# A change to a kernel

A Trainium2 kernel in Tile. Each change is traced through the code before it is run; then its result is given, and at the end why.

## The inputs

From the reference program:

~~~python
D_MODEL = 1024
BATCH = 1
SEQ = 512
DEPTH = 2
DEC_BATCH = 1
DEC_SEQ = 256
PAST_LEN = 128
N_MIXERS = 2
N_FOURIER_LAYERS = (DEPTH + 1) // 2
N_GDN_LAYERS = DEPTH // 2
FNET_GROUP_DIM = 128
FNET_GROUPS = D_MODEL // FNET_GROUP_DIM
GDN_HEAD_DIM = 128
GDN_HEADS = D_MODEL // GDN_HEAD_DIM
GDN_QK_DIM = GDN_HEADS * GDN_HEAD_DIM
GDN_V_DIM = GDN_HEADS * GDN_HEAD_DIM
GDN_QKV_DIM = 2 * GDN_QK_DIM + GDN_V_DIM
GDN_PROJ_DIM = GDN_QKV_DIM + GDN_V_DIM + 4 * GDN_HEADS
CONV_K = 5
CHUNK = 64
FFN_DIM = ((8 * D_MODEL + 3 * 256 - 1) // (3 * 256)) * 256
EPS = 1e-6
kernel_name = 'hybrid_fnet_gdn_adaln_encoder'
_drawn_inputs = setup_inputs
def setup_inputs(seed: int = 0) -> dict:
    key = jax.random.key(seed)
    ks = jax.random.split(key, 24)
    D = D_MODEL
    def nrm(k, shape, scale):
        return jax.random.normal(k, shape, jnp.float32) * scale
    dt = jnp.exp(jax.random.uniform(ks[13], (N_GDN_LAYERS, 2, GDN_HEADS), jnp.float32,
                                    minval=math.log(1e-3), maxval=math.log(1e-1)))
    return {
        'x_prompt': nrm(ks[0], (BATCH, SEQ, D), 1.0),
        'x_sample': nrm(ks[1], (DEC_BATCH, DEC_SEQ, D), 1.0),
        'c_prompt': nrm(ks[2], (BATCH, D), 1.0),
        'c_sample': nrm(ks[3], (DEC_BATCH, D), 1.0),
        'ada_w': nrm(ks[4], (DEPTH, D, 6 * D), 0.5 * D ** -0.5),
        'ada_b': nrm(ks[5], (DEPTH, 6 * D), 0.02),
        'norm_mix_g': 1.0 + nrm(ks[6], (DEPTH, D), 0.02),
        'norm_ffn_g': 1.0 + nrm(ks[7], (DEPTH, D), 0.02),
        'fnet_w': nrm(ks[8], (N_FOURIER_LAYERS, D, D), D ** -0.5),
        'fnet_b': nrm(ks[9], (N_FOURIER_LAYERS, D), 0.02),
        'gdn_w_in': nrm(ks[10], (N_GDN_LAYERS, D, GDN_PROJ_DIM), D ** -0.5),
        'gdn_conv_w': nrm(ks[11], (N_GDN_LAYERS, CONV_K, GDN_QKV_DIM), CONV_K ** -0.5),
        'gdn_a_log': jnp.log(jax.random.uniform(ks[12], (N_GDN_LAYERS, 2, GDN_HEADS), jnp.float32,
                                                minval=1.0, maxval=16.0)),
        'gdn_dt_bias': dt + jnp.log(-jnp.expm1(-dt)),
        'gdn_norm_g': 1.0 + nrm(ks[14], (N_GDN_LAYERS, GDN_HEAD_DIM), 0.02),
        'gdn_w_out': nrm(ks[15], (N_GDN_LAYERS, GDN_V_DIM, D), GDN_V_DIM ** -0.5),
        'ffn_w_gu': nrm(ks[16], (DEPTH, D, 2 * FFN_DIM), D ** -0.5),
        'ffn_w_down': nrm(ks[17], (DEPTH, FFN_DIM, D), FFN_DIM ** -0.5),
        'final_ada_w': nrm(ks[18], (D, 2 * D), 0.5 * D ** -0.5),
        'final_ada_b': nrm(ks[19], (2 * D,), 0.02),
        'final_norm_g': 1.0 + nrm(ks[20], (D,), 0.02),
    }
def setup_inputs(seed=0):
    import zlib
    import numpy as np
    out = dict(_drawn_inputs(seed))
    spreads = {}
    factors = {'norm_mix_g': 7.861,
     'norm_ffn_g': 7.021,
     'fnet_b': 8.0,
     'gdn_norm_g': 25.971,
     'final_norm_g': 9.345,
     'final_ada_b': 2.966}
    for name, (base, spread) in spreads.items():
        noise = np.random.default_rng([zlib.crc32(name.encode()), seed]).standard_normal(out[name].shape)
        drawn = base * np.exp(spread * noise) if base else spread * noise
        out[name] = __import__('jax').numpy.asarray(drawn.astype(out[name].dtype))
    for name, factor in factors.items():
        out[name] = (out[name] * factor).astype(out[name].dtype)
    return out
~~~

## The kernel

This version passes the check below. Parts that the changes do not touch are left out, as marked.

~~~python
import heapq
import math
from contextlib import ExitStack
import numpy as np
import concourse.bass as bass
import concourse.tile as tile
from concourse import mybir
from concourse._compat import with_exitstack
F32 = mybir.dt.float32
F32R = mybir.dt.float32r
AF = mybir.ActivationFunctionType
ALU = mybir.AluOpType
AX = mybir.AxisListType
PSUM = bass.MemoryType.PSUM
DRAM = bass.MemoryType.DRAM
P = 128
D = 1024
KC = D // P
S0, S1 = 512, 256
T = S0 + S1
NT = T // P
SEGS = ((0, S0), (S0, S1))
FFN = 2816
HC = FFN // P
H = 8
EPS = 1e-6
PARTS = ((0, 5), (5, 5), (10, 4), (14, 4), (18, 4))
HT = T // 2
HK = KC // 2
NEV0, NEV1 = S0 // 4 + 1, S1 // 4 + 1
BASE = 16
AT1 = 4
AD = (2, 2)
LEVELS = (16, 32, 64)
UN = (P + 1) * P
LANES = NT * P // BASE
LSTEP = BASE * (P + 1)
NEGBIG = -1e30
HOPS = (1150.0, 1150.0, 1150.0, 1150.0, 1150.0, 1150.0, 1150.0, 2300.0)
PLACES = (16500.0, 19000.0, 24500.0, 27500.0, 33000.0)
SCAN = 35000.0
_TAB = {}
def _tables():
    cols = {}
    parts = []
    def add(name, a):
        cols[name] = (sum(p.shape[1] for p in parts), a.shape[1])
        parts.append(a.astype(np.float32))
# ... lines 49 to 79 left out
COLS = _TAB["cols"]
FCOLS = _TAB["fcols"]
GCOLS = _TAB["n"] - FCOLS
# ... lines 83 to 87 left out
):
    nc = tc.nc
    V, A_, G = nc.vector, nc.scalar, nc.gpsimd
    const = ctx.enter_context(tc.tile_pool(name="const", reuse_waits="tile", bufs=1))
    hpool = ctx.enter_context(tc.tile_pool(name="hpool", reuse_waits="tile", bufs=1))
    dram = ctx.enter_context(tc.tile_pool(name="dram", reuse_waits="tile", bufs=1, space=DRAM))
    ident = const.tile([P, P], F32, name="ident")
    nc.sync.dma_start(ident, ident_d)
    ones = const.tile([P, P], F32, name="ones")
    V.memset(ones, 1.0)
    eps = const.tile([P, 1], F32, name="eps")
    V.memset(eps, EPS)
    lnq = const.tile([P, 1], F32, name="lnq")
    V.memset(lnq, -0.5 * math.log(P))
    def mm(out, lhsT, rhs, start=True, stop=True, **kw):
        return nc.tensor.matmul(out, lhsT, rhs, start=start, stop=stop, **kw)
    def ln_exp_tables(after):
        with tc.issue_after(after.ins):
            return nc.scalar.preload_act_table_set("natural_log_exp_and_others")
    weights = {}
    def weight_pools(stack, stg, parts):
        for name, bufs in (("stg", stg), ("wh", parts), ("wl", parts)):
            weights[name] = stack.enter_context(tc.tile_pool(name="w" + name, reuse_waits="tile", bufs=bufs))
    def split_w(src):
        n = src.shape[1]
        wh = weights["wh"].tile([P, HK, P], F32R, name="wh")
        wl = weights["wl"].tile([P, HK, P], F32R, name="wl")
        with tc.high_priority():
            A_.copy(wh[:, :n], src)
            V.tensor_tensor(wl[:, :n], src, wh[:, :n].bitcast(F32), ALU.subtract)
        return wh, wl
    def fetch(w2d, k0, kc, m0):
        stg = weights["stg"].tile([P, KC, P], F32, name="stg")
        if m0 is None:
            nc.sync.dma_start(stg, w2d[k0 * P : (k0 + 1) * P, :].rearrange("p (k n) -> p k n", n=P))
        else:
            nc.sync.dma_start(stg[:, :kc, :], w2d[k0 * P : (k0 + kc) * P, m0 : m0 + P].rearrange("(k p) n -> p k n", p=P))
        return stg
    def load_block(w2d, k0, kc, m0):
        stg = fetch(w2d, k0, kc, m0)
        ah, al = [], []
        step = kc if kc <= HK else (kc + 1) // 2
        for a in range(0, kc, step):
            n = min(step, kc - a)
            wh, wl = split_w(stg[:, a : a + n])
            ah += [wh[:, k] for k in range(n)]
            al += [wl[:, k] for k in range(n)]
        return ah, al
    def bank(pool, g=None):
        if pool.name == "ppr1":
            return pool.tile([P, SEGS[g][1]], F32, name=f"pr{g}", bufs=2 - g)
        return pool.tile([P, 512], F32, name="pr")
    def passes(ps, w, ah, al, first=True, **kw):
        kc = len(ah)
        for k in range(kc):
            for n, (a, b) in enumerate(((w[0], ah), (w[0], al), (w[1], ah))):
                last = mm(ps, a[k], b[k], start=(first and k == 0 and n == 0), stop=(k == kc - 1 and n == 2), **kw)
            yield last
    def product(pool, w, ah, al, kc, tick=None):
        out = []
        for g, (lo, ln) in enumerate(SEGS):
            ps = bank(pool, g)[:, :ln]
            for last in passes(ps, w, [a[:, lo : lo + ln] for a in ah[:kc]], [a[:, lo : lo + ln] for a in al[:kc]]):
                if tick:
                    tick(ln * 3 * 0.421, last)
            out.append(ps)
        return out
    def split_to(ah, al, src, eng=None):
        A_.copy(ah, src)
        (eng or V).tensor_tensor(al, src, ah.bitcast(F32), ALU.subtract)
    hh = [hpool.tile([P, T], F32R, name=f"hh{c}") for c in range(KC)]
    hl = [hpool.tile([P, T], F32R, name=f"hl{c}") for c in range(KC)]
    modT = const.tile([P, 14, KC, 2], F32, name="modT")
    biasT = const.tile([P, 14 * KC], F32, name="biasT")
    gT = const.tile([P, 50], F32, name="gT")
    cwT = const.tile([P, 120], F32, name="cwT")
    csT = const.tile([P, KC, 32], F32, name="csT")
    amod = const.tile([P, 5, KC, 2], F32, name="amod")
    def setup(ps_sm, wk):
        c16 = wk.tile([16, P], F32, name="c16")
# ... lines 168 to 170 left out
        rows = wk.tile([P, P], F32, name="rows")
        nc.scalar.dma_start(rows[0:96, :], ada_b.rearrange("l (s p) -> (l s) p", p=P))
        nc.scalar.dma_start(rows[96:112, :], final_ada_b.rearrange("(s p) -> s p", p=P))
        rows2 = wk.tile([P, P], F32, name="rows2")
# ... lines 175 to 179 left out
        rows3 = wk.tile([P, P], F32, name="rows3")
        nc.scalar.dma_start(rows3[0:120, :], gdn_conv_w.rearrange("l d (s p) -> (l d s) p", p=P))
        V.memset(csT, 0.0)
        pt = ps_sm.tile([P, 512], F32, name="sm")
# ... lines 184 to 186 left out
    def setup_rows(ps_sm, rows, rows2, rows3):
        pt = ps_sm.tile([P, 512], F32, name="sm")
        nc.tensor.transpose(pt[:, 16 : 16 + 112], rows[:112, :], ident[:112, :112])
        nc.tensor.transpose(pt[:, 128 : 128 + 49], rows2[:49, :], ident[:49, :49])
        nc.tensor.transpose(pt[:, 256 : 256 + 120], rows3[:120, :], ident[:120, :120])
        V.tensor_copy(biasT, pt[:, 16 : 16 + 112])
        V.tensor_copy(gT[:, :49], pt[:, 128 : 128 + 49])
        V.tensor_copy(cwT, pt[:, 256 : 256 + 120])
    def ada_steps(s, ps_sm, apool, cuts):
        w2d, c0 = (ada_w[s // 6], (s % 6) * D) if s < 12 else (final_ada_w, (s - 12) * D)
        ps = ps_sm.tile([P, 512], F32, name="sm")
        step = D // cuts
        for k in range(KC):
            for u in range(cuts):
                at = apool.tile([P, step], F32, name="at")
# ... lines 202 to 207 left out
        av = weights["av"].tile([P, 256], F32, name="av")
        V.tensor_copy(av, ps[:, 0:256])
        yield
        pt = ps_sm.tile([P, 512], F32, name="sm")
# ... lines 212 to 220 left out
    def ada(*args):
        for s in args[0]:
            yield from ada_steps(s, *args[1:])
    def advance(gen, n=1000):
        for _ in range(n):
            if next(gen, gen) is gen:
                break
    SH, SC = (0, 3, 6, 9, 12), (1, 4, 7, 10, 13)
    GATE = (2, 5, 8, 11)
    GOFF = (0, 16, 8, 24, 32)
    def make_amod(n):
        V.scalar_tensor_tensor(amod[:, n], modT[:, SC[n]], 1.0,
                               gT[:, GOFF[n] : GOFF[n] + KC].unsqueeze(2).to_broadcast([P, KC, 2]), ALU.add, ALU.mult)
    def rms_scale(xs, psp, sqs, load, pairs=False):
        parts = []
        for c in range(KC):
# ... lines 237 to 244 left out
        rs = sqs()
        if load:
            ins = ln_exp_tables(ins)
        for g, (lo, ln) in enumerate(SEGS):
# ... lines 249 to 254 left out
        return rs
    def modulated(n, c, x, rs, t):
        for g, (lo, ln) in enumerate(SEGS):
            V.scalar_tensor_tensor(t[:, lo : lo + ln], x[:, lo : lo + ln], amod[:, n, c, g : g + 1], rs[:, lo : lo + ln],
                                   ALU.mult, ALU.mult)
        return t
    def norm_h(n, xs, psp, wk, load=True):
        make_amod(n)
        rs = rms_scale(xs, psp, lambda: wk.tile([P, T], F32, name="sq", bufs=4), load)
        for c in range(KC):
            t = modulated(n, c, xs[c], rs, wk.tile([P, T], F32, name="nt", bufs=2))
            for g, (lo, ln) in enumerate(SEGS):
                sh = modT[:, SH[n], c, g : g + 1]
                A_.activation(hh[c][:, lo : lo + ln], t[:, lo : lo + ln], AF.Identity, bias=sh)
                V.scalar_tensor_tensor(hl[c][:, lo : lo + ln], t[:, lo : lo + ln], sh, hh[c][:, lo : lo + ln].bitcast(F32),
                                       ALU.add, ALU.subtract)
    def norm_blocks(n, xs, psp, wk, ext, load=True, pairs=False):
        def scratch():
            return wk.tile([P, T], F32R, name="g").bitcast(F32)
        make_amod(n)
        rs = rms_scale(xs, psp, scratch, load, pairs)
        eh = hh + [ext.tile([P, T], F32R, name=f"eh{i}") for i in range(6)]
        el = hl + [ext.tile([P, T], F32R, name=f"el{i}") for i in range(6)]
        lo, hi = slice(0, HT), slice(HT, T)
        ts = []
        for c in range(HK):
            ts.append([])
            for b in range(2):
                t = modulated(n, c + b * HK, xs[c + b * HK], rs, scratch())
                ts[c].append(t)
                for g, (a, ln) in enumerate(SEGS):
                    A_.activation(t[:, a : a + ln], t[:, a : a + ln], AF.Identity, bias=modT[:, SH[n], c + b * HK, g : g + 1])
                if b == 0:
                    u, v = 12 + c // 2, slice((c % 2) * HT, (c % 2 + 1) * HT)
                    split_to(eh[u][:, v], el[u][:, v], t[:, lo], G)
                else:
                    split_to(eh[c], el[c], t)
        for c in range(HK):
            ta, tb = ts[c]
            t12, t34 = scratch(), scratch()
            V.tensor_tensor(t12[:, lo], ta[:, hi], ta[:, lo], ALU.subtract)
            G.tensor_tensor(t34[:, lo], tb[:, hi], ta[:, hi], ALU.subtract)
            V.tensor_tensor(t12[:, hi], tb[:, hi], t12[:, lo], ALU.subtract)
            G.tensor_tensor(t34[:, hi], tb[:, lo], t12[:, hi], ALU.subtract)
            split_to(eh[4 + c], el[4 + c], t12)
            split_to(eh[8 + c], el[8 + c], t34)
        def half(o, s):
            return [e[:, s] for e in eh[o : o + HK]], [e[:, s] for e in el[o : o + HK]]
        b11 = tuple([e[12 + c // 2][:, (c % 2) * HT : (c % 2 + 1) * HT] for c in range(HK)] for e in (eh, el))
        return {1: b11, 2: half(0, lo), 3: half(0, hi), 5: half(4, lo), 6: half(4, hi), 7: half(8, lo), 4: half(8, hi)}
    def gate_up(wgu, m, blocks, psp, wk):
        stg_g, stg_u = fetch(wgu, 0, KC, m * P), fetch(wgu, 0, KC, FFN + m * P)
        a11, a12, a21, a22 = stg_g[:, :HK], stg_g[:, HK:], stg_u[:, :HK], stg_u[:, HK:]
        def comb(eng, a, b, op):
            t = wk.tile([P, HK, P], F32, name="ws", bufs=4)
            with tc.high_priority():
                eng.tensor_tensor(t, a, b, op)
            return t
        s1 = comb(G, a21, a22, ALU.add)
        s3 = comb(G, a11, a21, ALU.subtract)
        left = {1: split_w(a11), 2: split_w(a12)}
        s2 = comb(V, s1, a11, ALU.subtract)
        left[6] = split_w(s2)
        left[7] = split_w(s3)
        left[5] = split_w(s1)
        left[4] = split_w(a22)
        left[3] = split_w(comb(V, a12, s2, ALU.subtract))
        def block(n, ps, first=True):
            wh, wl = left[n]
            for _ in passes(ps[:, :HT], ([wh[:, k] for k in range(HK)], [wl[:, k] for k in range(HK)]), *blocks[n], first, skip_group_check=True):
                pass
        def keep(ps, name):
            t = wk.tile([P, HT], F32, name=name)
            with tc.high_priority():
                A_.copy(t, ps[:, :HT])
            return t
        sg = wk.tile([P, T], F32, name="sg", bufs=2)
        up = wk.tile([P, T], F32, name="up")
        px, pw, py = bank(psp), bank(psp), bank(psp)
        block(1, px)
        m1 = keep(px, "m1")
        block(2, pw)
        V.tensor_tensor(sg[:, :HT], pw[:, :HT], m1, ALU.add)
        A_.activation(sg[:, :HT], sg[:, :HT], AF.Silu)
        block(6, px, False)
        u2 = keep(px, "u2")
        block(7, py)
        m7 = keep(py, "m7")
        block(5, px, False)
        u4 = keep(px, "u4")
        G.tensor_tensor(up[:, HT:], m7, u4, ALU.add)
        block(4, py, False)
        V.tensor_tensor(up[:, :HT], py[:, :HT], u2, ALU.add)
        block(3, px, False)
        silu = A_.activation(sg[:, HT:], px[:, :HT], AF.Silu)
        V.tensor_tensor(sg, sg, up, ALU.mult)
        return sg, silu
    def residual(x, ps, gate, m):
        for g, (lo, ln) in enumerate(SEGS):
            V.scalar_tensor_tensor(x[:, lo : lo + ln], ps[g], modT[:, gate, m, g : g + 1], x[:, lo : lo + ln],
                                   ALU.mult, ALU.add)
    def ffn(l, blocks, xs, psp, wk, gt, between=None, last=None, done=None):
        for c0, cn in PARTS:
            gh, gl = [], []
            for i in range(cn):
                sg, silu = gate_up(ffn_w_gu[l], c0 + i, blocks, psp, wk)
                ah, al = gt.tile([P, T], F32R, name="g"), gt.tile([P, T], F32R, name="g")
                split_to(ah, al, sg)
                gh.append(ah)
                gl.append(al)
                if between:
                    between(AD[0])
            if last and c0 + cn == HC:
                last(silu)
            for m in range(KC):
                po = product(psp, load_block(ffn_w_down[l], c0, cn, m * P), gh, gl, cn)
                residual(xs[m], po, GATE[2 * l + 1], m)
                if between:
                    between(AD[1])
                if done and c0 + cn == HC:
                    done(m)
    xd = dram.tile([KC, P, T], F32, name="xd")
    with ExitStack() as l0:
        weight_pools(l0, 3, 5)
        xpool = l0.enter_context(tc.tile_pool(name="xpool0", reuse_waits="tile", bufs=1))
        xs = [xpool.tile([P, T], F32, name=f"x{c}") for c in range(KC)]
        psm = l0.enter_context(tc.tile_pool(name="psm0", reuse_waits="tile", bufs=2, space=PSUM))
        weights["av"] = l0.enter_context(tc.tile_pool(name="avp", reuse_waits="tile", bufs=1))
        ap0 = l0.enter_context(ExitStack())
        apool = ap0.enter_context(tc.tile_pool(name="apool", reuse_waits="tile", bufs=4))
        with ExitStack() as fs:
            pbig = fs.enter_context(tc.tile_pool(name="pbig0", reuse_waits="tile", bufs=3, space=PSUM))
            fp = fs.enter_context(tc.tile_pool(name="fp", reuse_waits="tile", bufs=1))
            wk = fs.enter_context(tc.tile_pool(name="fwk", reuse_waits="tile", bufs=2))
            ld, *rows = setup(psm, wk)
            pairs = ((0, 2), (1, 3), (4, 5))
            xt = [fp.tile([P, D], F32, name="xt", bufs=8) for j in range(NT)]
            ftab = fp.tile([P, FCOLS], F32, name="ftab")
# ... lines 393 to 397 left out
            even = [fp.tile([P, D], F32, name=f"even{i}") for i in range(3)]
            odd = [fp.tile([P, D], F32, name=f"odd{i}") for i in range(3)]
            for i, (a, b) in enumerate(pairs):
                ss = wk.tile([P, 2], F32, name="ss")
                with tc.issue_after(ld.ins):
                    for n, j in enumerate((a, b)):
                        junk = wk.tile([P, D], F32, name="junk", bufs=1)
# ... lines 405 to 407 left out
                xb = wk.tile([P, D], F32, name="junk", bufs=1)
# ... lines 409 to 411 left out
            NC, NS = S0 // 2 + S1 // 2 + 2, S0 // 2 + S1 // 2 - 2
            pcs = []
            for c in range(KC):
                pt = pbig.tile([P, 1024], F32, name="big")
# ... lines 416 to 422 left out
            for c in range(KC):
                pcs.append(fp.tile([P, NC + NS], F32, name="xt", bufs=8))
                ps = pbig.tile([P, 1024], F32, name="big")
# ... lines 426 to 441 left out
            shs = fp.tile([P, KC, 2], F32, name="shs")
# ... lines 443 to 445 left out
            for c in range(KC):
# ... lines 447 to 452 left out
                pf = pbig.tile([P, 1024], F32, name="big")
# ... lines 454 to 457 left out
                cs_ = wk.tile([P, NC + NS], F32, name="cs_")
                A_.copy(cs_[:, NC:], pf[:, 512 : 512 + NS])
                A_.copy(cs_[:, :NC], pf[:, :NC])
                mx = wk.tile([P, T], F32, name="mx")
# ... lines 462 to 471 left out
        with ExitStack() as fs:
            fp = fs.enter_context(tc.tile_pool(name="fp2", reuse_waits="tile", bufs=1))
            ppr = fs.enter_context(tc.tile_pool(name="ppr0", reuse_waits="tile", bufs=6, space=PSUM))
            advance(ada((2,), psm, apool, 1))
            steps = ada((4, 3), psm, apool, 1)
            gb = fp.tile([P, KC, 2], F32, name="gb")
            V.tensor_tensor(gb, modT[:, 2], gT[:, 40:48].unsqueeze(2).to_broadcast([P, KC, 2]), ALU.mult)
            for m in range(KC):
                po = product(ppr, load_block(fnet_w[0], 0, KC, m * P), hh, hl, KC)
                for g, (lo, ln) in enumerate(SEGS):
                    A_.activation(xs[m][:, lo : lo + ln], xs[m][:, lo : lo + ln], AF.Identity, bias=gb[:, m, g : g + 1])
                residual(xs[m], po, 2, m)
                advance(steps, 3)
        ap0.close()
        with ExitStack() as fs:
            apool = fs.enter_context(tc.tile_pool(name="apool1", reuse_waits="tile", bufs=AT1))
            wk = fs.enter_context(tc.tile_pool(name="wk0", reuse_waits="tile", bufs=1))
            gt = fs.enter_context(tc.tile_pool(name="gt0", reuse_waits="tile", bufs=10))
            ext = fs.enter_context(tc.tile_pool(name="ext0", reuse_waits="tile", bufs=1))
            ppr = fs.enter_context(tc.tile_pool(name="ppr0b", reuse_waits="tile", bufs=6, space=PSUM))
            blocks = norm_blocks(1, xs, ppr, gt, ext)
            steps = ada((5, 7, 6, 8, 10, 9, 11, 13, 12), psm, apool, 2)
            ffn(0, blocks, xs, ppr, wk, gt, lambda n: advance(steps, n))
            advance(steps)
        with ExitStack() as fs:
            wk = fs.enter_context(tc.tile_pool(name="wk0n", reuse_waits="tile", bufs=1))
            ppr = fs.enter_context(tc.tile_pool(name="ppr0n", reuse_waits="tile", bufs=6, space=PSUM))
# ... lines 499 to 501 left out
    ogd = dram.tile([H, P, T], F32, name="ogd")
    xe = dram.tile([KC, P, T], F32, name="xe")
    gcd = dram.tile([NT * 16, P], F32, name="gcd")
    with ExitStack() as gs:
        weight_pools(gs, 2, 4)
        ga = gs.enter_context(tc.tile_pool(name="ga", reuse_waits="tile", bufs=1))
        gp = gs.enter_context(tc.tile_pool(name="gp", reuse_waits="tile", bufs=1))
        dgp = gs.enter_context(tc.tile_pool(name="dgp", reuse_waits="tile", bufs=2, space=DRAM))
        psm = gs.enter_context(tc.tile_pool(name="psm1", reuse_waits="tile", bufs=3, space=PSUM))
        pax = gs.enter_context(tc.tile_pool(name="pax1", reuse_waits="tile", bufs=2, space=PSUM))
        ppr = gs.enter_context(tc.tile_pool(name="ppr1", reuse_waits="tile", bufs=1, space=PSUM))
        win = gdn_w_in[0]
        gtab = gp.tile([P, GCOLS], F32, name="gtab")
        nc.sync.dma_start(gtab, tab_d[:, FCOLS:])
        def mask(name, n=1):
            o, w = COLS[name]
            o -= FCOLS
            m = gtab[:, o : o + w]
            return m if n == 1 else m.unsqueeze(1).to_broadcast([P, n, w])
        def work(name="wa", bufs=2):
            return ga.tile([P, T + 2], F32, name=name, bufs=bufs)
        al = gp.tile([P, 16], F32, name="al")
        nc.sync.dma_start(al, gdn_a_log[0].rearrange("a h -> (a h)").partition_broadcast(P))
        dtb = gp.tile([P, 16], F32, name="dtb")
# ... lines 526 to 530 left out
        for g, (lo, ln) in enumerate(SEGS):
            A_.copy(abT[:, lo : lo + ln], pab[g])
        abk = gp.tile([P, NT, 32], F32, name="uu")
        for j in range(NT):
            pt = psm.tile([P, 512], F32, name="sm")
# ... lines 536 to 538 left out
        lg = gp.tile([P, NT, 32], F32, name="rl")
        A_.activation(lg, abk, AF.Abs)
        A_.activation(lg, lg, AF.Exp, scale=-1.0)
        A_.activation(lg, lg, AF.Ln, bias=1.0)
        gg = gp.tile([P, NT, 16], F32, name="tmp")
        V.scalar_tensor_tensor(gg, abk[:, :, 0:16], 0.0, lg[:, :, 0:16], ALU.max, ALU.add)
        V.scalar_tensor_tensor(gg, gg, -1.0, al.unsqueeze(1).to_broadcast([P, NT, 16]), ALU.mult, ALU.mult)
        ngml = gp.tile([P, NT, 16], F32, name="ngml")
        V.scalar_tensor_tensor(ngml, abk[:, :, 16:32], 0.0, lg[:, :, 16:32], ALU.min, ALU.subtract)
        gc = gp.tile([P, NT, 16], F32, name="gc")
        pt = psm.tile([P, 512], F32, name="sm")
# ... lines 550 to 555 left out
        tot = gp.tile([P, NT, 16], F32, name="tot")
        V.tensor_copy(tot, pt[:, 96:192].rearrange("p (t h) -> p t h", h=16))
        kds = gp.tile([P, NT, 16], F32, name="kds")
# ... lines 559 to 561 left out
        neg = gp.tile([P, NT, 16], F32, name="neg")
        A_.activation(neg, gc, AF.Exp)
        V.tensor_scalar(neg, neg, -1.0, None, ALU.mult)
        pt = psm.tile([P, 512], F32, name="sm")
        nc.tensor.transpose(pt[:96, :P], gc.rearrange("p t h -> p (t h)"), ident)
        gcr = gp.tile([96, P], F32, name="xx", bufs=4)
# ... lines 568 to 570 left out
        def dram_full(t):
            return bass.AP(t.tensor, t.offset, [[P, P], [UN, NT], [1, P]])
        def dram_lanes(t):
            return bass.AP(t.tensor, t.offset, [[LSTEP, LANES], [P, BASE], [1, BASE]])
        solved = [dgp.tile([NT * UN], F32, name=f"solved{i}", bufs=1) for i in range(2)]
# ... lines 576 to 580 left out
        eye16 = gtab[:LANES, o16 : o16 + BASE * BASE]
        def silu_factor(e, src, eng):
            eng.tensor_scalar(e, src, -44.0, None, ALU.max)
            A_.activation(e, e, AF.Exp, scale=-1.0)
            A_.activation(e, e, AF.Ln, bias=1.0)
            A_.activation(e, e, AF.Exp, scale=-1.0)
        line = {"now": 0.0, "n": 0, "due": []}
        scanned = set()
        def at_time(t, fn):
            line["n"] += 1
            heapq.heappush(line["due"], (t, line["n"], fn))
        def run_next():
            t, _, fn = heapq.heappop(line["due"])
            with tc.issue_after(line["ins"]):
                fn()
        def tick(ns, ins):
            line["ins"] = ins.ins
            line["now"] += ns
            while line["due"] and line["due"][0][0] <= line["now"]:
                run_next()
        def drain():
            while line["due"]:
                line["now"] = max(line["now"], line["due"][0][0])
                run_next()
        def run(gen):
            def step():
                wait = next(gen, None)
                if wait is not None:
                    at_time(line["now"] + wait, step)
            return step
        pad = ga.tile([P, T + 6], F32, name="pad")
# ... lines 612 to 614 left out
        def conv_block(h, which, pool, tag, bufs):
# ... lines 616 to 629 left out
            out = pool.tile([P, T], F32, name=tag, bufs=bufs)
# ... lines 631 to 633 left out
        def feat_norm(src, scale, bias, pool, sq, rs):
            A_.activation(sq, src, AF.Square)
            for lo, ln in SEGS:
                ps = pool.tile([P, 512], F32, name="ax" if pool is pax else "sm")
                mm(ps[:, :ln], ones, sq[:, lo : lo + ln])
                A_.activation(rs[:, lo : lo + ln], ps[:, :ln], AF.Ln, bias=eps, scale=scale)
            A_.activation(rs, rs, AF.Exp, scale=-0.5, bias=bias)
            return rs
        def tiles6(ap):
            return ap.rearrange("p (t i) -> p t i", i=P)
        NB = 3
        def pairwise(lhs, rhs, done, transpose=False):
            for b0 in range(0, NT, NB):
                pt = pax.tile([P, 512], F32, name="ax")
                for i in range(NB):
                    sl = slice((b0 + i) * P, (b0 + i + 1) * P)
                    o = pt[:, i * P : (i + 1) * P]
                    if transpose:
                        nc.tensor.transpose(o, lhs[:, sl], ident)
                    else:
                        mm(o, lhs[:, sl], rhs[:, sl])
                done(b0, tiles6(pt[:, : NB * P]))
        def token_major(src, name):
            out = gp.tile([P, NT, P], F32, name=name, bufs=2)
            pairwise(src, None, lambda b0, ps: A_.copy(out[:, b0 : b0 + NB], ps), transpose=True)
            return out
        def both(ap, n=NT):
            return ap.unsqueeze(1).to_broadcast([P, 2, n, P])
        def prepare(h):
            def col(t, d, j):
                return t[:, j, d * 8 + h : d * 8 + h + 1]
            pm = gp.tile([P, 2, NT, P], F32, name="pm", bufs=2)
            for d in range(2):
                nc.sync.dma_start(pm[:, d], gcd_v[h, d].partition_broadcast(P))
            base = line["now"]
            kT = conv_block(h, 1, gp, "kT", 2)
            qd = gp.tile([P, 2, NT, P], F32, name="qd", bufs=2)
            A_.activation(qd, pm, AF.Exp)
            for d in range(2):
                G.affine_select(pm[:, d], pm[:, d], pattern=[[0, NT], [1 - 2 * d, P]], compare_op=ALU.is_ge, fill=NEGBIG,
                                base=0, channel_multiplier=2 * d - 1)
                for j in range(NT):
                    A_.activation(pm[:, d, j], pm[:, d, j], AF.Exp, bias=col(ngml, d, j))
            at = gp.tile([P, NT, P], F32, name="at", bufs=2)
            V.tensor_tensor(at, pm[:, 0], pm[:, 1], ALU.add)
            out = {"pm": pm, "qd": qd, "at": at, "kT": kT}
            def norm_k():
                rs = feat_norm(kT, 1.0, 0.0, pax, work()[:, :T], work("we")[:, :T])
                V.tensor_tensor(kT, kT, rs, ALU.mult)
            def chunk_kk():
                pairwise(kT, kT, lambda b0, ps: V.tensor_tensor(at[:, b0 : b0 + NB], ps, at[:, b0 : b0 + NB], ALU.mult))
                atd = dgp.tile([NT * UN], F32, name="atd")
                nc.sync.dma_start(dram_full(atd), at)
                out["cc"] = solve(h, atd)
                out["kk"] = token_major(kT, "kk")
            def norm_q():
                rs = feat_norm(qT, 1.0, lnq, pax, work()[:, :T], work("we")[:, :T])
                V.tensor_tensor(qT, qT, rs, ALU.mult)
                V.tensor_tensor(qd, qd, both(tiles6(qT)), ALU.mult)
            def chunk_kq():
                pairwise(kT, qT, lambda b0, ps: V.tensor_tensor(pm[:, :, b0 : b0 + NB], both(ps, NB), pm[:, :, b0 : b0 + NB], ALU.mult))
            def values():
                out["vk"] = token_major(vT, "vk")
            for t, fn in zip(PLACES, (norm_k, chunk_kk, norm_q, chunk_kq, values)):
                at_time(base + t, fn)
            at_time(base + SCAN, run(scan(h, out)))
            qT = conv_block(h, 0, ga, "qT", 1)
            vT = conv_block(h, 2, ga, "vT", 1)
            wb = load_block(win, 0, KC, 3 * D + h * P)
            pz = product(ppr, wb, hh, hl, KC, tick)
            e = work("we")[:, :T]
            zs = gp.tile([P, T], F32, name="zs", bufs=2)
            with tc.high_priority():
                for g, (lo, ln) in enumerate(SEGS):
                    A_.copy(zs[:, lo : lo + ln], pz[g])
            silu_factor(e, zs, G)
            V.tensor_tensor(zs, e, zs, ALU.mult)
            out["zs"] = zs
        def solve(h, atd):
            se = V
            uu = gp.tile([LANES, 2, BASE * BASE], F32, name="uu")
# ... lines 715 to 717 left out
            rl = gp.tile([LANES, 2, BASE * BASE], F32, name="rl")
            V.tensor_copy(rl, eye16.unsqueeze(1).to_broadcast([LANES, 2, BASE * BASE]))
            r4 = rl.rearrange("p d (a b) -> p d a b", b=BASE)
            tmp = gp.tile([LANES, BASE * BASE // 2], F32, name="tmp")
# ... lines 722 to 730 left out
            cc = gp.tile([P, NT, P], F32, name="cc", bufs=2)
            nc.sync.dma_start(cc, dram_full(solved[h % 2]))
            return cc
        def invert(h, at, cc):
            rr = gp.tile([P, 2, NT, P], F32, name="rr")
            halves = range(0, NT, NB)
            for lv in LEVELS:
                r1, r2, ps = {}, {}, {}
                for b0 in halves:
                    cm = cc[:, b0 : b0 + NB]
                    r1[b0] = gp.tile([P, NB, P], F32, name="r1", bufs=2)
                    r2[b0] = gp.tile([P, NB, P], F32, name="r2", bufs=2)
# ... lines 743 to 751 left out
                for b0 in halves:
                    pt = psm.tile([P, 512], F32, name="sm")
                    for i in range(NB):
                        nc.tensor.transpose(pt[:, i * P : (i + 1) * P], r1[b0][:, i], ident)
                    t1[b0] = gp.tile([P, NB, P], F32, name="t1", bufs=2)
# ... lines 757 to 759 left out
                for b0 in halves:
                    pt = psm.tile([P, 512], F32, name="sm")
                    for i in range(NB):
                        mm(pt[:, i * P : (i + 1) * P], at[:, b0 + i], t1[b0][:, i])
                    zz[b0] = gp.tile([P, NB, P], F32, name="r1", bufs=2)
                    V.tensor_tensor(zz[b0], tiles6(pt[:, : NB * P]), mask(f"L{lv}", NB), ALU.mult)
                yield HOPS[2]
                for b0 in halves:
                    cm = cc[:, b0 : b0 + NB]
                    pt = psm.tile([P, 512], F32, name="sm")
# ... lines 770 to 778 left out
        def scan(h, src):
            pm, qd, kT, kk = src["pm"], src["qd"], src["kT"], src["kk"]
            def col(t, d, j):
                return t[:, j, d * 8 + h : d * 8 + h + 1]
            rr = yield from invert(h, src["at"], src["cc"])
            vk, zs = src["vk"], src["zs"]
            st = gp.tile([P, 2, NT, P], F32, name="st")
            yy = gp.tile([P, 2, NT, P], F32, name="yy")
            orders = ((0, (0, 1, 2, 3)), (1, (3, 2, 1, 0)), (0, (4, 5)), (1, (5, 4)))
            for stp in range(4):
# ... lines 789 to 792 left out
                for d, od, j in live:
                    if stp == 0:
                        xx[d, j] = vk[:, j]
                    else:
                        pk = psm.tile([P, 512], F32, name="sm")
                        mm(pk[:, :P], kT[:, j * P : (j + 1) * P], st[:, d, j])
                        xx[d, j] = gp.tile([P, P], F32, name="xx", bufs=4)
                        V.scalar_tensor_tensor(xx[d, j], pk[:, :P], col(neg, d, j), vk[:, j], ALU.mult, ALU.add)
                yield HOPS[4]
                for d, od, j in live:
                    py = psm.tile([P, 512], F32, name="sm")
                    mm(py[:, :P], rr[:, d, j], xx[d, j])
                    if stp + 1 < len(od):
                        yk[d, j] = gp.tile([P, P], F32, name="yk", bufs=4)
# ... lines 807 to 810 left out
                for d, od, j in live:
# ... lines 812 to 814 left out
                    pu = psm.tile([P, 512], F32, name="sm")
# ... lines 816 to 822 left out
            ob = gp.tile([P, T], F32, name="ob")
            for b0 in range(0, NT, NB):
                po = psm.tile([P, 512], F32, name="sm")
# ... lines 826 to 835 left out
            sq = gp.tile([P, NT, P], F32, name="sqo").rearrange(flat)
            yield HOPS[7]
            rs = feat_norm(ob, 1.0 / P, 0.0, psm, sq, gp.tile([P, 2, NT, P], F32, name="rr")[:, 0].rearrange(flat))
            V.scalar_tensor_tensor(ob, ob, gT[:, 48:49], rs, ALU.mult, ALU.mult)
            V.tensor_tensor(zs, ob, zs, ALU.mult)
            nc.sync.dma_start(ogd[h], zs)
            scanned.add(h)
# ... lines 843 to 850 left out
        for m in range(KC):
            po = product(ppr, load_block(gdn_w_out[0], 0, H - 1, m * P), hh, hl, H - 1, tick)
            xm = work("we")[:, :T]
            nc.sync.dma_start(xm, xd[m])
            residual(xm, po, GATE[2], m)
            nc.sync.dma_start(xe[m], xm)
        drain()
    with ExitStack() as l1:
        weight_pools(l1, 3, 5)
        xpool = l1.enter_context(tc.tile_pool(name="xpool1", reuse_waits="tile", bufs=1))
        xs = [xpool.tile([P, T], F32, name=f"x{c}") for c in range(KC)]
        ppr = l1.enter_context(tc.tile_pool(name="ppr2", reuse_waits="tile", bufs=8, space=PSUM))
        for c in range(KC):
            nc.sync.dma_start(xs[c], xe[c])
        wk = l1.enter_context(tc.tile_pool(name="wk1", reuse_waits="tile", bufs=1))
        gt = l1.enter_context(tc.tile_pool(name="gt1", reuse_waits="tile", bufs=10))
        eps_ = l1.enter_context(ExitStack())
        ext = eps_.enter_context(tc.tile_pool(name="ext1", reuse_waits="tile", bufs=1))
        ob = gt.tile([P, T], F32R, name="g").bitcast(F32)
        nc.sync.dma_start(ob, ogd[H - 1])
        split_to(hh[H - 1], hl[H - 1], ob)
        wh, wl = load_block(gdn_w_out[0], H - 1, KC, None)
        for m in range(KC):
            po = product(ppr, (wh[m : m + 1], wl[m : m + 1]), hh[H - 1 :], hl[H - 1 :], 1)
            residual(xs[m], po, GATE[2], m)
        blocks = norm_blocks(3, xs, ppr, gt, ext, False, True)
        make_amod(4)
        end = {}
        def last(silu):
            eps_.close()
            fk = end["fk"] = l1.enter_context(tc.tile_pool(name="fk", reuse_waits="tile", bufs=1))
            end["load"] = ln_exp_tables(silu)
            shb = end["shb"] = fk.tile([P, 2, D], F32, name="shb")
# ... lines 884 to 889 left out
            end["y"] = [fk.tile([P, D], F32, name=f"y{j}") for j in range(NT)]
            end["acc"] = fk.tile([P, T], F32, name="acc")
        def finish(m):
            fk, y, acc = end["fk"], end["y"], end["acc"]
            dg = fk.tile([P, 2, P], F32, name="dg")
# ... lines 895 to 899 left out
            sq = acc if m == 0 else fk.tile([P, T], F32, name="sqf", bufs=2)
# ... lines 901 to 907 left out
        ps = bank(ppr)
        for j in range(NT):
            mm(ps[:, j : j + 1], acc[:, j * P : (j + 1) * P], ones[:, 0:1])
        rs = fk.tile([P, NT], F32, name="rsf")
# ... lines 912 to 922 left out
_INS = ['x_prompt', 'x_sample', 'c_prompt', 'c_sample', 'ada_w', 'ada_b', 'norm_mix_g', 'norm_ffn_g', 'fnet_w', 'fnet_b',
        'gdn_w_in', 'gdn_conv_w', 'gdn_a_log', 'gdn_dt_bias', 'gdn_norm_g', 'gdn_w_out', 'ffn_w_gu', 'ffn_w_down',
        'final_ada_w', 'final_ada_b', 'final_norm_g']
_OUTS = [((1, S0, D), 'float32'), ((1, S1, D), 'float32')]
def kernel(**inputs):
# ... lines 928 to 933 left out
    for name, a in host:
        arrays[f"in_{name}_dram"] = a
        args.append(nc.dram_tensor(f"in_{name}_dram", a.shape, mybir.dt.from_np(a.dtype), kind="ExternalInput").ap())
    for i, (shape, dtype) in enumerate(_OUTS):
        args.append(nc.dram_tensor(f"out_{i}_dram", shape, mybir.dt.from_np(np.dtype(dtype)), kind="ExternalOutput").ap())
# ... lines 939 to 943 left out
~~~

## The check

Each version is built for the chip and then run in the instruction-level simulator with its race detector on. The run must end, and the outputs must be finite and agree with the reference within bounds. A version can fail by a data race, a semaphore race, a deadlock, NaN or inf, wrong values, a read of memory that it has not written, or a refusal by the build. The simulator fills memory that was never written with NaN and refuses most reads of bytes that still belong to an earlier tile. Tile gives a tile its slot at its first write; tiles of one tag take their slots in the order in which the code first writes them, while other ready work may be reordered; a deadlock over slots is found when the kernel is built. The race detector takes semaphore waits and drains, with what follows from them, as order. Queue order serves between TensorE's matmuls and transposes, except in the row-tile case below; on another engine it does not order a compute instruction's write after an earlier compute instruction's read, whatever the distance. It also counts as data races, when nothing orders them, two engines on one PSUM bank and 32-partition quadrant, reads included; two matmuls from different row tiles of one tiling mode into one bank and quadrant; and two Pool instructions in which different Q7 cores both read or both write the same 16 partitions, the cores being counted from each operand's start partition. A wait on an engine's compute instruction covers its earlier compute instructions. Most reads of SBUF or PSUM bytes last written under another tensor's name are refused, padding included.

## Change 1, to the kernel above

~~~diff
--- before.py
+++ after.py
@@ -31,6 +31,10 @@
 BASE = 16
 AT1 = 4
 AD = (2, 2)
+WS = 2
+ST = 4
+M7 = 2
+WP = 5
 LEVELS = (16, 32, 64)
 UN = (P + 1) * P
 LANES = NT * P // BASE
@@ -280,10 +284,12 @@
         for c in range(HK):
             ts.append([])
             for b in range(2):
-                t = modulated(n, c + b * HK, xs[c + b * HK], rs, scratch())
+                t, m = scratch(), c + b * HK
+                V.tensor_tensor(t, xs[m], rs, ALU.mult)
                 ts[c].append(t)
                 for g, (a, ln) in enumerate(SEGS):
-                    A_.activation(t[:, a : a + ln], t[:, a : a + ln], AF.Identity, bias=modT[:, SH[n], c + b * HK, g : g + 1])
+                    A_.activation(t[:, a : a + ln], t[:, a : a + ln], AF.Identity, bias=modT[:, SH[n], m, g : g + 1],
+                                  scale=amod[:, n, m, g : g + 1])
                 if b == 0:
                     u, v = 12 + c // 2, slice((c % 2) * HT, (c % 2 + 1) * HT)
                     split_to(eh[u][:, v], el[u][:, v], t[:, lo], G)
@@ -302,53 +308,71 @@
             return [e[:, s] for e in eh[o : o + HK]], [e[:, s] for e in el[o : o + HK]]
         b11 = tuple([e[12 + c // 2][:, (c % 2) * HT : (c % 2 + 1) * HT] for c in range(HK)] for e in (eh, el))
         return {1: b11, 2: half(0, lo), 3: half(0, hi), 5: half(4, lo), 6: half(4, hi), 7: half(8, lo), 4: half(8, hi)}
-    def gate_up(wgu, m, blocks, psp, wk):
-        stg_g, stg_u = fetch(wgu, 0, KC, m * P), fetch(wgu, 0, KC, FFN + m * P)
-        a11, a12, a21, a22 = stg_g[:, :HK], stg_g[:, HK:], stg_u[:, :HK], stg_u[:, HK:]
-        def comb(eng, a, b, op):
-            t = wk.tile([P, HK, P], F32, name="ws", bufs=4)
+    def gate_up(wgu, ms, blocks, psp, wk):
+        def comb(eng, out, a, b, op):
             with tc.high_priority():
-                eng.tensor_tensor(t, a, b, op)
-            return t
-        s1 = comb(G, a21, a22, ALU.add)
-        s3 = comb(G, a11, a21, ALU.subtract)
-        left = {1: split_w(a11), 2: split_w(a12)}
-        s2 = comb(V, s1, a11, ALU.subtract)
-        left[6] = split_w(s2)
-        left[7] = split_w(s3)
-        left[5] = split_w(s1)
-        left[4] = split_w(a22)
-        left[3] = split_w(comb(V, a12, s2, ALU.subtract))
-        def block(n, ps, first=True):
-            wh, wl = left[n]
-            for _ in passes(ps[:, :HT], ([wh[:, k] for k in range(HK)], [wl[:, k] for k in range(HK)]), *blocks[n], first, skip_group_check=True):
+                eng.tensor_tensor(out, a, b, op)
+        def parts(src):
+            wh, wl = split_w(src)
+            return [wh[:, k] for k in range(HK)], [wl[:, k] for k in range(HK)]
+        def left(m):
+            stg_g, stg_u = fetch(wgu, 0, KC, m * P), fetch(wgu, 0, KC, FFN + m * P)
+            a11, a12, a21, a22 = stg_g[:, :HK], stg_g[:, HK:], stg_u[:, :HK], stg_u[:, HK:]
+            yield parts(a11)
+            yield parts(a12)
+            s1 = wk.tile([P, HK, P], F32, name="s1", bufs=WS)
+            comb(G, s1, a21, a22, ALU.add)
+            comb(G, a21, a11, a21, ALU.subtract)
+            comb(V, a11, s1, a11, ALU.subtract)
+            yield parts(a11)
+            yield parts(a21)
+            yield parts(s1)
+            yield parts(a22)
+            comb(V, a12, a12, a11, ALU.subtract)
+            yield parts(a12)
+        def keep(dst, ps):
+            with tc.high_priority():
+                A_.copy(dst, ps[:, :HT])
+        def run(jobs):
+            gens = [passes(ps[:, :HT], w, *blocks[n], first, skip_group_check=True) for n, w, ps, first in jobs]
+            for _ in zip(*gens):
                 pass
-        def keep(ps, name):
-            t = wk.tile([P, HT], F32, name=name)
-            with tc.high_priority():
-                A_.copy(t, ps[:, :HT])
-            return t
-        sg = wk.tile([P, T], F32, name="sg", bufs=2)
-        up = wk.tile([P, T], F32, name="up")
-        px, pw, py = bank(psp), bank(psp), bank(psp)
-        block(1, px)
-        m1 = keep(px, "m1")
-        block(2, pw)
-        V.tensor_tensor(sg[:, :HT], pw[:, :HT], m1, ALU.add)
-        A_.activation(sg[:, :HT], sg[:, :HT], AF.Silu)
-        block(6, px, False)
-        u2 = keep(px, "u2")
-        block(7, py)
-        m7 = keep(py, "m7")
-        block(5, px, False)
-        u4 = keep(px, "u4")
-        G.tensor_tensor(up[:, HT:], m7, u4, ALU.add)
-        block(4, py, False)
-        V.tensor_tensor(up[:, :HT], py[:, :HT], u2, ALU.add)
-        block(3, px, False)
-        silu = A_.activation(sg[:, HT:], px[:, :HT], AF.Silu)
-        V.tensor_tensor(sg, sg, up, ALU.mult)
-        return sg, silu
+        def step(ns):
+            jobs = []
+            for n, ps, first, then in ns:
+                for i in each:
+                    jobs.append(((n, next(lefts[i]), ps[i], first), then, i))
+            jobs.sort(key=lambda job: job[2])
+            if len(ms) > 1 and ns[0][0] in (1, 6):
+                run([job[0] for job in jobs])
+                for _, then, i in jobs:
+                    then(i)
+            else:
+                for job, then, i in jobs:
+                    run([job])
+                    then(i)
+        each = range(len(ms))
+        lefts = [left(m) for m in ms]
+        sg = [wk.tile([P, T], F32, name="sg", bufs=2) for _ in ms]
+        up = [wk.tile([P, T], F32, name="up", bufs=2) for _ in ms]
+        m7 = [wk.tile([P, HT], F32, name="m7", bufs=M7) for _ in ms]
+        px, pw, py = ([bank(psp) for _ in ms] for _ in range(3))
+        silu = []
+        def gate1(i):
+            V.tensor_tensor(sg[i][:, :HT], pw[i][:, :HT], sg[i][:, :HT], ALU.add)
+            A_.activation(sg[i][:, :HT], sg[i][:, :HT], AF.Silu)
+        def gate2(i):
+            silu.append(A_.activation(sg[i][:, HT:], px[i][:, :HT], AF.Silu))
+            V.tensor_tensor(sg[i], sg[i], up[i], ALU.mult)
+        def up2(i):
+            keep(up[i][:, HT:], px[i])
+            G.tensor_tensor(up[i][:, HT:], m7[i], up[i][:, HT:], ALU.add)
+        step(((1, px, True, lambda i: keep(sg[i][:, :HT], px[i])), (2, pw, True, gate1)))
+        step(((6, px, False, lambda i: keep(up[i][:, :HT], px[i])), (7, py, True, lambda i: keep(m7[i], py[i]))))
+        step(((5, px, False, up2),
+              (4, py, False, lambda i: V.tensor_tensor(up[i][:, :HT], py[i][:, :HT], up[i][:, :HT], ALU.add))))
+        step(((3, px, False, gate2),))
+        return sg, silu[-1]
     def residual(x, ps, gate, m):
         for g, (lo, ln) in enumerate(SEGS):
             V.scalar_tensor_tensor(x[:, lo : lo + ln], ps[g], modT[:, gate, m, g : g + 1], x[:, lo : lo + ln],
@@ -356,8 +380,9 @@
     def ffn(l, blocks, xs, psp, wk, gt, between=None, last=None, done=None):
         for c0, cn in PARTS:
             gh, gl = [], []
-            for i in range(cn):
-                sg, silu = gate_up(ffn_w_gu[l], c0 + i, blocks, psp, wk)
+            for ms in [(0, 1), *((m,) for m in range(2, cn))] if c0 == 0 else [(c0 + i,) for i in range(cn)]:
+              sgs, silu = gate_up(ffn_w_gu[l], ms, blocks, psp, wk)
+              for sg in sgs:
                 ah, al = gt.tile([P, T], F32R, name="g"), gt.tile([P, T], F32R, name="g")
                 split_to(ah, al, sg)
                 gh.append(ah)
@@ -375,12 +400,12 @@
                     done(m)
     xd = dram.tile([KC, P, T], F32, name="xd")
     with ExitStack() as l0:
-        weight_pools(l0, 3, 5)
         xpool = l0.enter_context(tc.tile_pool(name="xpool0", reuse_waits="tile", bufs=1))
         xs = [xpool.tile([P, T], F32, name=f"x{c}") for c in range(KC)]
         psm = l0.enter_context(tc.tile_pool(name="psm0", reuse_waits="tile", bufs=2, space=PSUM))
         weights["av"] = l0.enter_context(tc.tile_pool(name="avp", reuse_waits="tile", bufs=1))
         ap0 = l0.enter_context(ExitStack())
+        weight_pools(ap0, 2, 4)
         apool = ap0.enter_context(tc.tile_pool(name="apool", reuse_waits="tile", bufs=4))
         with ExitStack() as fs:
             pbig = fs.enter_context(tc.tile_pool(name="pbig0", reuse_waits="tile", bufs=3, space=PSUM))
@@ -484,6 +509,7 @@
                 advance(steps, 3)
         ap0.close()
         with ExitStack() as fs:
+            weight_pools(fs, ST, WP)
             apool = fs.enter_context(tc.tile_pool(name="apool1", reuse_waits="tile", bufs=AT1))
             wk = fs.enter_context(tc.tile_pool(name="wk0", reuse_waits="tile", bufs=1))
             gt = fs.enter_context(tc.tile_pool(name="gt0", reuse_waits="tile", bufs=10))
@@ -838,7 +864,10 @@
             rs = feat_norm(ob, 1.0 / P, 0.0, psm, sq, gp.tile([P, 2, NT, P], F32, name="rr")[:, 0].rearrange(flat))
             V.scalar_tensor_tensor(ob, ob, gT[:, 48:49], rs, ALU.mult, ALU.mult)
             V.tensor_tensor(zs, ob, zs, ALU.mult)
-            nc.sync.dma_start(ogd[h], zs)
+            if h < H - 1:
+                nc.sync.dma_start(ogd[h], zs)
+            else:
+                split_to(hh[h], hl[h], zs)
             scanned.add(h)
         for h in range(H):
             prepare(h)
@@ -856,7 +885,7 @@
             nc.sync.dma_start(xe[m], xm)
         drain()
     with ExitStack() as l1:
-        weight_pools(l1, 3, 5)
+        weight_pools(l1, ST, WP)
         xpool = l1.enter_context(tc.tile_pool(name="xpool1", reuse_waits="tile", bufs=1))
         xs = [xpool.tile([P, T], F32, name=f"x{c}") for c in range(KC)]
         ppr = l1.enter_context(tc.tile_pool(name="ppr2", reuse_waits="tile", bufs=8, space=PSUM))
@@ -866,9 +895,6 @@
         gt = l1.enter_context(tc.tile_pool(name="gt1", reuse_waits="tile", bufs=10))
         eps_ = l1.enter_context(ExitStack())
         ext = eps_.enter_context(tc.tile_pool(name="ext1", reuse_waits="tile", bufs=1))
-        ob = gt.tile([P, T], F32R, name="g").bitcast(F32)
-        nc.sync.dma_start(ob, ogd[H - 1])
-        split_to(hh[H - 1], hl[H - 1], ob)
         wh, wl = load_block(gdn_w_out[0], H - 1, KC, None)
         for m in range(KC):
             po = product(ppr, (wh[m : m + 1], wl[m : m + 1]), hh[H - 1 :], hl[H - 1 :], 1)
~~~

### Trace

1. Hunks in order.
 - Constants `WS = 2`, `ST = 4`, `M7 = 2`, `WP = 5`.
 - `norm_blocks`: `modulated` gives way to a V multiply by `rs`, with `scale=amod[...]` on the ACT op; tag "g".
 - `gate_up`: takes a tuple `ms`. Weight combinations go in place in `stg`; new tag `s1`; m1, u2 and u4 live in `sg` and `up`; up to 6 "pr" banks.
 - `ffn`: indices 0 and 1 are paired when `c0 == 0`.
 - `l0`: weight pools move into `ap0` (2, 4), then into the FFN `fs` (ST, WP).
 - `scan`: head 7 is split straight into `hh[7]`, `hl[7]`.
 - `l1`: pools (ST, WP); the `ob` reload and its split go.

2. `norm_blocks`. Old value: (x·amod)·rs, then + shift. New: t = x·rs over [P, 768], then Identity with scale and bias. The Trainium skill's ScalarE page gives `func(scale * in + bias)` with [P,1] pointer operands, so the value is equal up to rounding. `rs` already covered both segments, since `modulated` read both. `amod[:, n]` is written by `make_amod(n)` at the top. The new local `m` clobbers nothing printed; `lo` stays a slice. One "g" tile per trip, as before: 8 `ts` plus t12 and t34 make 10, after `rs` is released.

3. Is the in-place weight algebra right? In `left`: parts(a11), parts(a12); s1 = a21+a22; a21 = a11−a21 (the old s3, with a11 still original); a11 = s1−a11 (the old s2); yields a11, a21, s1, a22; then a12 = a12−a11, which is a12−s2. The old `left` numbering is 1, 2, 6, 7, 5, 4, 3, and the `step` calls ask for (1,2), (6,7), (5,4), (3). `next(lefts[i])` runs over i inside n, so each generator is drained in that order. The match is exact.

4. Could an in-place write overtake a split's read? `A_.copy` and V subtract read a11 before `comb(V, a11, s1, a11)`, and G's s3 reads it too. All are accesses of one `stg` tile, and Tile's tracking orders write-after-read pairs with semaphores; `high_priority` alters choice among ready work only. G reads a21 to add into s1, then G writes a21: same tile, tracked again, and both start at partition 0, so each Q7 core keeps its own 16 partitions. Operands are SBUF, legal for G.

5. Does `zip(*gens)` lose matmuls? Each `passes` has kc = 4 yields, each after three matmuls. Rounds 1 to 4 resume every generator; round 5 ends at the first generator, and the others have only their end left. Nothing is dropped. For one job it is a plain loop.

6. PSUM, pair case. Sorted jobs of step one: (1,px0), (2,pw0), (1,px1), (2,pw1), interleaved over four banks, each with its own start=True at k=0, n=0. The skill's PSUM page says first_mm clears only its own bank, so the interleaving harms no group. Step two adds py0 and py1: six banks. `ppr0b` has 6 with psm0's 2; `ppr2` has 8. The next `gate_up` needs 3, freed by gate1, gate2 and the py add, all issued earlier in code. First writes come in the order px0, pw0, px1, pw1, py0, py1, without a cycle.

7. Accumulation. px carries 1, 6, 5, 3 with reads after 1, 6 and 5; py carries 7, 4 with a read after 7. In steps one and two the `then` calls follow the run; step three sorts to 5_0, up2(0), 4_0, add, then i=1. Each read precedes the next matmul into that bank in code, and bank tracking serializes PE with ACT or V. Sums: sg low = pw + m1, then Silu; up low = py + u2; up high = m7 + u4, where u4 lands in `up[:, HT:]` by ACT and G adds from SBUF. `gate2` multiplies the halves. These equal the old formulas. Every V add has one PSUM input.

8. Slots, pair case. `stg`: 2 fetches × 2 = 4 = ST. `wh`/`wl`: each step splits 4 before its matmuls, within 5; the next step's splits wait on earlier matmuls already issued. s1: 2 = WS, last read by parts(s1) in step three. `sg`, `up`, `m7`: 2 each. For m=2 all wait on releases whose accessors precede it. A cycle over slots? Each wait points backwards in code, so none forms. Does m=2's sg wait on `split_to(ah, al, sg)`? Yes, and its two "g" tiles are available: 5 indices × 2 = 10.

9. Space in the FFN scope of l0, per partition. Weights before 12288+20480 = 32768, now 16384+10240+10240 = 36864. wk before: ws 8192, sg 6144, up 3072, four halves 6144 = 23552; now 4096+6144+6144+3072 = 19456. Both sum to 56320. Rest: const about 4396, hpool 49152, xpool 24576, av 1024, apool1 8192, gt 30720, ext 36864. Total about 211244 of about 208 KiB, the same as before. In l1 the same two changes cancel, so the `fk` room is unchanged. The first l0 scope shrinks by 8192.

10. Pool lifetimes. `ap0` holds the weight pools and apool; pbig0/fp/fwk and fp2/ppr0 are closed before `ap0.close()`, so nesting is last-in first-out. `load_block` of `fnet_w` needs 1 stg and 2 wh, within 2 and 4. After the FFN scope the weight pools are closed; lines 499-501 in wk0n are left out, and whether they use weights is not shown.

11. Head 7 into `hh[7]`. Is `hh[7]` still wanted as projection input? Each product ticks 8·768·3·0.421 ≈ 7760; the four of prepare(7) take about 31040, below SCAN = 35000, and scan adds waits. So the split is issued after the last KC-wide product. The `gdn_w_out` loop passes kc = H−1 = 7, and `ah[:kc]` leaves out index 7. Lines 843-850 are left out; no guess is made on them.

12. Is it complete by l1? `drain()` runs all due steps before the scope ends. `split_to(hh[h], hl[h], zs)` writes all 768 columns by ACT and V from zs in `gp`. The removed DMA pair carried the ogd[7] ordering; now the l1 product reads `hh[H - 1 :]` directly, a tracked tile dependency. ogd[7] has no printed reader left. Same fp32 source, so the same split.

13. `ffn` indexing. c0=0: (0,1), 2, 3, 4, five sgs in order; other parts are singles c0+i. `between` fires once per sg. `silu[-1]` is the last Silu, and `last` sees it from a single.

14. Weighing: no fault found. Riskiest access: the early overwrite of `hh[7]`, closed by `at_time(base + SCAN, ...)` lying past the four products and by kc = H−1 in the output loop. Second: the six-bank pair in `ppr0b`, closed by `bufs=6`. The forecast is a pass, with the left-out lines as the remaining doubt.

Verdict before the run: it passes the check (chance of passing: 86 in 100).

### Result

The version passed the check.

## Why change 1 passed

A near version deadlocked:

~~~text
DeadlockException: Deadlock detected!
Tile stg_1578 (needed by I-1579, InstDMACopy from kernel.py::127) is waiting for a slot of tag 'stg' (without tag= or offset=, a tile's tag is its name) of pool 'wstg' (bufs=3); all of that tag's slots are held by stg_1568, stg_1570, stg_1576.
If the tiles on a line above must be live at the same time, raise bufs= for their tag or give some of them another tag.
  line 963, in kernel: with tile.TileContext(nc) as tc:
~~~

From that version to this one (the hunks that bear on the fault; 3 others are left out):

~~~diff
--- before.py
+++ after.py
@@ -32,5 +32,6 @@
 AT1 = 4
 AD = (2, 2)
-WS = 3
+WS = 2
+ST = 4
 M7 = 2
 WP = 5
@@ -400,5 +401,4 @@
     xd = dram.tile([KC, P, T], F32, name="xd")
     with ExitStack() as l0:
-        weight_pools(l0, 3, WP)
         xpool = l0.enter_context(tc.tile_pool(name="xpool0", reuse_waits="tile", bufs=1))
         xs = [xpool.tile([P, T], F32, name=f"x{c}") for c in range(KC)]
@@ -509,4 +510,5 @@
         ap0.close()
         with ExitStack() as fs:
+            weight_pools(fs, ST, WP)
             apool = fs.enter_context(tc.tile_pool(name="apool1", reuse_waits="tile", bufs=AT1))
             wk = fs.enter_context(tc.tile_pool(name="wk0", reuse_waits="tile", bufs=1))
@@ -884,5 +886,5 @@
         drain()
     with ExitStack() as l1:
-        weight_pools(l1, 3, WP)
+        weight_pools(l1, ST, WP)
         xpool = l1.enter_context(tc.tile_pool(name="xpool1", reuse_waits="tile", bufs=1))
         xs = [xpool.tile([P, T], F32, name=f"x{c}") for c in range(KC)]
~~~

The likeliest break is slot supply for `stg` in the paired call `(0, 1)`. `left` calls `fetch` twice, and `step` starts both generators before any matmul, so four `stg` tiles are live: two per index. Each index's first tile is read until `parts(a12)` in the last step, and its second until `parts(a22)` in the third.

The near version had `weight_pools(l0, 3, WP)`. Its message shows the fourth tile, `stg_1578`, waiting while `stg_1568`, `stg_1570` and `stg_1576` hold all three slots. Likely cycle: block 6 of index 1 needs its second tile. The earliest release among the holders is index 0's second tile, after `parts(a22)`. Its `wh` tile is first written after the `wh` tile for block 6 of index 1. The message names the tiles and the tag but not this chain.

Here `ST = 4` with `weight_pools(fs, ST, WP)` gives all four a slot. `weight_pools(l1, ST, WP)` does the same for the second FFN, which also pairs at `c0 == 0`. The deciding rule, that a tile gets its slot at first write and that tiles of one tag are first written in code order, comes from the stated check. The slot count comes from the code and the message.

On a chip. No chip run of this version is shown, and a pass in the simulator leaves that open.

The trace in hindsight. The forecast was right. Step 8 decided it: "2 fetches × 2 = 4 = ST". Step 14 ranked the `hh[7]` overwrite and the PSUM banks above this tighter place.

Step 8 is false in "each step splits 4": in the pair, `step(((3, px, False, gate2),))` splits 2. Five slots still suffice. Step 9's "const about 4396" is low: the printed const tiles sum to 4400 before padding, and the total is still under about 208 KiB.

Step 11 rested on left-out `conv_block` lines for three of its four ticking products; steps 10 and 12 lean on left-out lines too. The pass settles those doubts for the simulator.

To carry over. When a change starts two generators that each stage tiles before either finishes, multiply the staged tiles that must be live at the same time per generator by the number of generators and compare with that tag's `bufs`, in every scope that opens the pool and runs the generators.
